# A change to a kernel

A Trainium2 kernel in raw Bass. Each change is traced through the code before it is run; then its result is given, and at the end why.

## The inputs

From the reference program:

~~~python
D_MODEL = 2048
BATCH = 1
SEQ = 512
DEPTH = 1
D_MIX = D_MODEL
WIDTH_A = D_MIX // 2
WIDTH_B = D_MIX - WIDTH_A
CHUNK = 128
HEADS_A = 8
DH_A = WIDTH_A // HEADS_A
HEADS_B = 16
DH_B = WIDTH_B // HEADS_B
Q_BLOCK = 128
EPS = 1e-6
SPLIT_SIZES = (WIDTH_A, WIDTH_A, WIDTH_A, WIDTH_B, WIDTH_B, WIDTH_B, WIDTH_B, HEADS_B)
D_IN = sum(SPLIT_SIZES)
DEPTH_2 = 2
GRID_W = 64
CTX_LEN = 256
GLA_HEADS = 4
GLA_DK = 256
GLA_DV = 256
GLA_KEY_W = GLA_HEADS * GLA_DK
GLA_VAL_W = GLA_HEADS * GLA_DV
GLA_GATE_RANK = 16
GLA_TAU = 16.0
GLA_CHUNK = 64
CONV_W = D_MODEL // 2
CONV_K = 3
POOL_W = D_MODEL
POOL_WINDOWS = (2, 4, 8, 16)
POOL_GROUP = POOL_W // len(POOL_WINDOWS)
E_SIZES = (GLA_KEY_W, GLA_VAL_W, GLA_GATE_RANK, GLA_GATE_RANK, GLA_KEY_W, GLA_VAL_W,
           CONV_W, CONV_W, CONV_W, CONV_W)
E_IN = sum(E_SIZES)
E_STATE_COLS = GLA_KEY_W + GLA_VAL_W + 2 * GLA_GATE_RANK
E_MIX = GLA_VAL_W + CONV_W
O_IN = 2 * POOL_W
LN_EPS = 1e-5
_drawn_inputs = setup_inputs
def setup_inputs(seed=0):
    out = dict(first_inputs(seed))
    for name, value in second_inputs(seed + 1).items():
        if name != "x":
            out[name + "_2"] = value
    return out
def setup_inputs(seed=0):
    import zlib
    import numpy as np
    out = dict(_drawn_inputs(seed))
    spreads = {}
    factors = {'b_ada': 4.917,
     'ln_v_b': 8.0,
     'ctx_2': 8.0,
     'c_ctx_2': 8.0,
     'b_ada_2': 6.424,
     'w_gate_f_2': 8.0,
     'b_gate_f_2': 8.0,
     'w_gate_b_2': 8.0,
     'b_gate_b_2': 8.0,
     'gla_norm_w_2': 47.913,
     'pool_scale_2': 46.305}
    for name, (base, spread) in spreads.items():
        noise = np.random.default_rng([zlib.crc32(name.encode()), seed]).standard_normal(out[name].shape)
        drawn = base * np.exp(spread * noise) if base else spread * noise
        out[name] = jnp.asarray(drawn.astype(out[name].dtype))
    for name, factor in factors.items():
        out[name] = (out[name] * factor).astype(out[name].dtype)
    return out
~~~

## The kernel

This version passes the check below. Parts that the changes do not touch are left out, as marked.

~~~python
import numpy as np
import concourse.bass as bass
from concourse import mybir
P = 128
D = 2048
S = 512
SC = 256
KT = D // P
GC = 512
NT = S // P
NTC = SC // P
EPS, LN_EPS = 1e-6, 1e-5
ALPHA = float(np.float32(4.0 ** 0.25))
TAU = 16.0
HEADS_A, HEADS_B, DH_B = 8, 16, 64
# ... lines 16 to 18 left out
RING = 4
RAW = 4
NEG = -1.0e30
B1, E_IN = "w_in", "w_in_e_2"
def plan():
    g = []
    def add(name, w, col, n, mode, operand, kt=KT, tile0=0, tok=S, width=GC):
# ... lines 26 to 49 left out
    for i in range(4):
        g.append(dict(name="pool", i=i, n=4, w=f"w_pool_2.{i}", col=0, width=GC, mode="T", operand=6,
                      kt=4, tile0=4 * i, tok=S, part=None))
    add("wo3", "w_out_o_2", 0, 4, "T", 7)
    first = {}
    kc = 0
    for n, x in enumerate(g):
        x["kc"] = kc
# ... lines 58 to 69 stand in the diff
N_START = 8
# ... lines 71 to 78 left out
T_LEVEL = [2 if n % 3 == 2 and n < 12 else 1 for n in range(2 * len(LEVELS))]
# ... lines 80 to 92 stand in the diff
AT_RT, AT_WG, AT_VE, AT_ST, AT_VH, AT_G, AT_E, AT_M, AT_AM, AT_R, AT_QB = (
# ... lines 94 to 98 left out
class Build:
    def __init__(self, nc, A, out):
# ... lines 101 to 106 left out
        self.Y = sb("Y", [P, KT, S])
        self.w_raw = sb("w_raw", [P, RAW, 2, GC])
        self.w_hi = sb("w_hi", [P, RING, GC], f32r)
        self.w_lo = sb("w_lo", [P, RING, GC], f32r)
        self.a_raw = sb("a_raw", [P, 2, 2, GC])
        self.acc = sb("acc", [P, 2, 2, GC])
# ... lines 113 to 117 left out
        self.small = sb("small", [P, 96])
        self.arena = sb("arena", [P, ARENA])
        self.ps = nc.alloc_psum_tensor("ps", [P, 8, GC], f32)
        c = self.const
        self.ident, self.ones = c[:, 0:P], c[:, P:2 * P]
# ... lines 123 to 127 left out
        self.f_sp = nc.dram_tensor("f_spill", (HEADS_B, S), f32, kind="Internal").ap()
        self.s_sp = nc.dram_tensor("state_spill", (P, GLA_HEADS, 4 * DK), f32, kind="Internal").ap()
        self.c_sp = nc.dram_tensor("conv_spill", (P, 2 * GLA_HEADS, 4 * S), f32, kind="Internal").ap()
        self.sems = {}
        self.bank_free = [self.sem("even_banks_free"), self.sem("odd_banks_free")]
        self.w_in = [self.sem(f"weights_in_{i}") for i in range(RAW)]
        self.a_in = [self.sem(f"modulation_in_{i}") for i in range(2)]
        self.start_in = [self.sem(f"start_in_{i}") for i in range(8)]
    def at(self, word, *shape):
        n = 1
        for k in shape:
            n *= k
        assert word + n <= ARENA, (word, shape)
        v = self.arena[:, word:word + n]
        if len(shape) == 2:
            v = v.rearrange("p (a b) -> p a b", a=shape[0])
        if len(shape) == 3:
            v = v.rearrange("p (a b c) -> p a b c", a=shape[0], b=shape[1])
        return v
    def sem(self, name):
        if name not in self.sems:
            self.sems[name] = self.nc.alloc_semaphore(name)
        return self.sems[name]
    def weight(self, g):
        name, _, part = g["w"].partition(".")
        w = self.A[name]
        w = w[0, int(part)] if part else w[0]
        return w.rearrange("(k p) n -> p k n", p=P)
def ordinal(n):
    return sum(x["part"] is not None for x in GROUPS[:n])
# ... lines 158 to 160 left out
def tmp_uses(n):
    return sum(x["name"] in TMP_USERS for x in GROUPS[:n])
def sync_program(B, sp):
    A, sem, at = B.A, B.sem, B.at
    rows = B.Y[:, 15, :].rearrange("p (r c) -> p r c", c=P)
# ... lines 166 to 195 left out
        pair, kt = divmod(n, KT)
# ... lines 197 to 208 left out
        sp.wait_ge(sem("scaled"), 4 * (m + 1))
# ... lines 210 to 212 left out
        slot = (g["kc"] // 2 + m) % RAW
        if g["kc"] + 2 * m >= 2 * RAW:
            sp.wait_ge(sem("lo_done"), r * 8 + (g["kc"] + 2 * m - 2 * RAW + 2))
        tiles = slice(2 * m, 2 * m + 2) if isinstance(r, int) else bass.ds(r * 8 + 2 * m, 2)
        sp.dma_start(B.w_raw[:, slot, :, 0:g["width"]],
                     B.weight(g)[:, tiles, g["col"]:g["col"] + g["width"]]).then_inc(B.w_in[slot], 16)
    def modulation(n, m):
        part, o = GROUPS[n]["part"], ordinal(n)
# ... lines 221 to 226 left out
            sp.wait_ge(sem("part_tile"), KT * o + 2 * m - 2)
        sp.dma_start(B.a_raw[:, m % 2, :, :], src[:, 2 * m:2 * m + 2, c:c + GC]).then_inc(B.a_in[m % 2], 16)
    def stream(n, middle=None):
        pairs = GROUPS[n]["kt"] // 2
        before = n and GROUPS[n - 1]["part"] is not None
        if GROUPS[n]["part"] is None and not before and not middle and pairs == 8 and GROUPS[n]["name"] != "egb":
            with sp.Fori(0, 2) as r:
                for m in range(4):
                    weights(n, m, r)
            return
        for m in range(pairs):
            weights(n, m)
            if GROUPS[n]["name"] == "egb":
                conv_loads(GROUPS[n]["i"], m)
            if m < LAG and before and not (middle and m == 2):
                modulation(n - 1, 8 - LAG + m)
            if middle and m == 1:
                if before:
                    modulation(n - 1, 7)
                middle()
            if m >= LAG:
                modulation(n, m - LAG)
    def residual(n):
        i = GROUPS[n]["i"]
        if i == 0:
            if GROUPS[n]["name"] == "wo2":
                sp.wait_ge(sem("conv_done"), 8)
            sp.wait_ge(sem("spilled"), 16 * (1 + ("wo1", "wo2", "wo3").index(GROUPS[n]["name"])))
            sp.wait_ge(B.bank_free[(n - 1) % 2], (n - 1) // 2 + 1)
# ... lines 256 to 270 stand in the diff
        sp.dma_start(B.s_sp.rearrange("p h w -> p (h w)"), at(AT_STO, 1, 4096)[:, 0, :]).then_inc(sem("states_spilled"), 16)
    def head_loads(i):
        at_int = isinstance(i, int)
        gate_weights(B, sp, at(AT_WG, 2, DK), slice(0, DK) if at_int else bass.ds(i * DK, DK), sem("head_in"))
        sp.dma_start(at(AT_ST, 1, 4 * DK)[:, 0, :], B.s_sp[:, i, :] if at_int else
                     B.s_sp[:, bass.ds(i, 1), :].rearrange("p o w -> p (o w)")).then_inc(sem("head_in"), 16)
    def beside_store(k, i):
        sp.wait_ge(sem("beside_left"), i * 8 + (4 * k + 8))
        rows = B.c_sp[:, 2 * i + k, :] if isinstance(i, int) else \
            B.c_sp[:, bass.ds(i * 2 + k, 1), :].rearrange("p o w -> p (o w)")
        sp.dma_start(rows, B.a_raw[:, :, :, :].rearrange("p a b c -> p (a b c)")).then_inc(sem("beside_stored"), 16)
    def head_turn(i):
        g = GROUPS[FIRST["beside"]]
        for m in range(KT):
            slot = (g["kc"] // 2 + m) % RAW
            sp.wait_ge(sem("lo_done"), i * 32 + (g["kc"] + 2 * m - 2 * RAW + 2))
            col = g["col"] + m // 8 * GC
# ... lines 288 to 302 left out
    def conv_loads(i, m):
# ... lines 304 to 308 left out
        if 0 <= j < 8:
            if j >= CONV_SLOTS:
                sp.wait_ge(sem("conv_done"), j - CONV_SLOTS + 1)
# ... lines 312 to 318 stand in the diff
    sp.dma_start(at(AT_BS, 1, HEADS_A * P)[:, 0, :],
                 A["b_s"].rearrange("o h t -> o (h t)").to_broadcast([P, HEADS_A * P])).then_inc(sem("bs_in"), 16)
    names = [x["name"] for x in GROUPS]
    for n, name in enumerate(names):
        g = GROUPS[n]
        if name == "beside":
            if g["i"] == 0:
# ... lines 326 to 331 stand in the diff
            for r, v in enumerate(("ln_v_g", "ln_v_b")):
                sp.dma_start(at(TMP, 2, 1024)[:, r, :], A[v].to_broadcast([P, 1024])).then_inc(sem("ln_rows_in"), 16)
        stream(n, middles.get(n))
        if name == "q" and g["i"] == 0:
            sp.wait_ge(sem("f_summed"), 1)
            sp.dma_start(B.f_sp, B.arena[96:112, AT_F:AT_F + S]).then_inc(sem("f_spilled"), 16)
            sp.wait_ge(sem("f_spilled"), 16)
            for b in range(NT):
                sp.dma_start(at(AT_FQ, NT, HEADS_B)[:, b, :],
                             B.f_sp[:, b * P:(b + 1) * P].rearrange("h p -> p h")).then_inc(sem("f_cols_in"), 16)
# ... lines 342 to 360 left out
    pair, kt = divmod(n, KT)
    return 34 * pair + 2 + 2 * (kt + 1)
def pool_program(B, pool):
    nc, sem, at = B.nc, B.sem, B.at
# ... lines 365 to 377 left out
def scalar_program(B, act):
    nc, sem, at, ps, Y = B.nc, B.sem, B.at, B.ps, B.Y
    ACT = mybir.ActivationFunctionType
    f32 = mybir.dt.float32
    Act = nc.scalar.activation
    def high_tile(c, width):
        raw, fill = c // 2 % RAW, c // (2 * RAW)
        if c % 2 == 0:
            act.wait_ge(B.w_in[raw], 16 * (fill + 1))
# ... lines 387 to 396 stand in the diff
                    if t % 2 == 0:
                        act.wait_ge(B.w_in[raw], r * 16 + 16 * (t // (2 * RAW) + 1))
                    act.wait_ge(sem("w_used"), r * 8 + (t - RING + 1))
# ... lines 400 to 410 stand in the diff
            for j in range(8):
                if CONV_AT[j] == (GROUPS[n]["i"], t):
                    act.wait_ge(sem(f"conv_in_{j}"), 16)
                    x = at(AT_CONV, CONV_SLOTS, 4, S)[:, j % CONV_SLOTS, 3, :]
                    Act(x, x, ACT.Silu).then_inc(sem("conv_gate"), 1)
    def split_hi(operand, src, tok=S, tiles=KT, ready=None):
        if operand:
            last = max(x["kc"] + x["kt"] for x in GROUPS if x["operand"] == operand - 1)
# ... lines 419 to 424 stand in the diff
            return at(TMP, 4, S)[:, t % 4, 0:tok]
        split_hi(operand, src, tok)
    def from_y(operand, first=0, tiles=KT):
# ... lines 428 to 457 left out
            last.then_inc(sem("scaled"), 1)
# ... lines 459 to 461 left out
    Act(B.vec[:, 0:48], B.vec[:, 0:48], ACT.Silu).then_inc(sem("vec_ready"), 1)
    for t in range(KT):
# ... lines 464 to 477 stand in the diff
        else:
            ahead(n)
        bank = 4 * (n % 2)
        free = B.bank_free[n % 2]
        if name not in DVE_EVAC:
            act.wait_ge(sem("w_used"), g["kc"] + g["kt"])
        banks = ps[:, bank:bank + 4, :]
# ... lines 485 to 504 left out
        if name == "v":
            Act(at(AT_V, NT, 1024)[:, :, i * GC:(i + 1) * GC], banks, ACT.Copy).then_inc(free, 1)
            if i == 1:
# ... lines 508 to 518 stand in the diff
            from_y(1)
        if name == "wo1" and i == 3:
            from_mod(2, SC)
# ... lines 522 to 555 left out
    for t in range(NT):
        for j in range(4):
# ... lines 558 to 561 left out
            Act(at(AT_OUT, 2, D)[:, t % 2, j * GC:(j + 1) * GC], ps[:, k % 4, :], ACT.Copy).then_inc(sem("out_taken"), 1)
        nc.scalar.drain().then_inc(sem("out_rows"), 1)
CONV_AT = [(0, 9), (0, 12), (0, 15), (1, 1), (1, 4), (1, 7), (1, 10), (1, 13)]
# ... lines 565 to 596 stand in the diff
    Act = nc.scalar.activation
    tc = at(AT_TC, 8, GC)
# ... lines 599 to 601 left out
    Act(tc, tc, ACT.Exp, scale=-1.0)
    nc.scalar.drain()
    Act(tc, tc, ACT.Ln, bias=1.0).then_inc(sem("ctx_log"), 1)
# ... lines 605 to 609 left out
def gla_scalar(B, act):
    nc, sem, at, ps, Y = B.nc, B.sem, B.at, B.ps, B.Y
    ACT = mybir.ActivationFunctionType
    Act = nc.scalar.activation
# ... lines 614 to 616 left out
    first = FIRST["beside"]
    kc = GROUPS[first]["kc"]
# ... lines 619 to 621 left out
    act.wait_ge(sem("part_tile"), KT * ordinal(first))
    with act.Fori(0, GLA_HEADS) as i:
        made = 4
        def high_to(tiles):
            nonlocal made
            while made < tiles:
                c = kc + made
                if c % 2 == 0:
                    act.wait_ge(B.w_in[c // 2 % RAW], i * 64 + 16 * (c // (2 * RAW) + 1))
                act.wait_ge(sem("w_used"), i * 32 + (c - RING + 1))
                Act(B.w_hi[:, c % RING, :], B.w_raw[:, c // 2 % RAW, c % 2, :], ACT.Copy).then_inc(sem("hi_done"), 1)
                made += 1
        def leave(k):
            act.wait_ge(sem("w_used"), i * 32 + (kc + KT * (k + 1)))
# ... lines 636 to 648 left out
        Act(tmp, tmp, ACT.Exp, scale=-1.0)
        high_to(6)
        nc.scalar.drain()
        Act(tmp, tmp, ACT.Ln, bias=1.0).then_inc(sem("g_log"), 1)
# ... lines 653 to 689 left out
def tensor_program(B, pe):
    nc, sem, at, ps, Y = B.nc, B.sem, B.at, B.ps, B.Y
    f32 = mybir.dt.float32
    mm = nc.tensor.matmul
    def turn(out, src, rows=P):
# ... lines 695 to 701 left out
    def tile_products(g, n, slot, t, taken=None, left=None):
        bank = 4 * (n % 2)
        k = g["tile0"] + t
        first, last_t = t == 0, t == g["kt"] - 1
# ... lines 706 to 713 left out
                    pe.wait_ge(sem("part_taken"), taken)
# ... lines 715 to 722 left out
                    pe.wait_ge(sem("part_taken"), taken)
# ... lines 724 to 738 left out
            pe.wait_ge(sem("lo_done"), c(g["kc"] + t + 1, 32))
            pe.wait_ge(sem("op_tile"), KT * g["operand"] + g["tile0"] + t + 1)
            tile_products(g, n, (g["kc"] + t) % RING, t, taken if t == 0 else None).then_inc(sem("w_used"), 1)
            if hook and t == 5:
                o = ordinal(n)
                pe.wait_ge(sem("part_tile"), c(KT * o, 2 * KT))
# ... lines 745 to 761 left out
    rows = Y[:, 15, :].rearrange("p (r c) -> p r c", c=P)
# ... lines 763 to 766 left out
        last = turn(ps[:, 0, r * P:r * P + k], rows[0:k, r, :], k)
# ... lines 768 to 778 left out
        last = turn(ps[:, 5 + h // 4, h % 4 * P:(h % 4 + 1) * P], at(AT_WS_RAW, HEADS_A, P)[:, h, :])
# ... lines 780 to 784 left out
    def run(first, pairs):
        beside = lambda n: [GROUPS[k]["part"] is not None for k in (n - 2, n - 1, n)]
        assert all(beside(first + 2 * k) == beside(first) for k in range(pairs))
        if pairs == 1:
            group(first)
            group(first + 1)
        else:
            with pe.Fori(0, pairs) as r:
                group(first, r)
                group(first + 1, r)
    F = FIRST
    run(F["va"], 1)
    group(F["f"])
# ... lines 798 to 804 stand in the diff
    c_tok = at(AT_CTOK, NTC, D)
    for n in range(F["cr"] - 2, F["cr"]):
        pe.wait_ge(B.bank_free[n % 2], n // 2 + 1)
# ... lines 808 to 825 left out
    run(F["wo2"], 1)
    run(F["wo2"] + 2, 1)
    norm_sums(2)
# ... lines 829 to 835 stand in the diff
    norm_sums(3)
    norm_squares(3)
    for t in range(NT):
        for j in range(4):
            k = 4 * t + j
            pe.wait_ge(sem("scaled"), 4 * 3 + j + 1)
# ... lines 842 to 846 left out
def mixer_tensor(B, pe):
    nc, sem, at, ps, Y = B.nc, B.sem, B.at, B.ps, B.Y
    mm = nc.tensor.matmul
    for n in (FIRST["v"], FIRST["v"] + 1):
        pe.wait_ge(B.bank_free[n % 2], n // 2 + 1)
    pe.wait_ge(sem("part_taken"), ordinal(FIRST["v"] + 1))
    pe.wait_ge(sem("value_normed"), 1)
    pe.wait_ge(sem("ws_masked"), 1)
    for h in range(HEADS_A):
        for b in range(NT):
            last = mm(ps[:, h, b * P:(b + 1) * P], at(AT_VA, NT, 1024)[:, b, h * P:(h + 1) * P],
                      at(AT_WST, HEADS_A, P)[:, h, :], start=True, stop=True)
        last.then_inc(sem("mixing"), 1)
    pe.wait_ge(sem("mixed"), HEADS_A)
# ... lines 861 to 906 stand in the diff
    for d in range(2):
# ... lines 908 to 914 left out
    for d in range(2):
        for t in range(NTC):
            for c in range(2):
                bank = 4 * d + 2 * t + c
# ... lines 919 to 924 left out
    keys, vc = at(AT_TC, 2, 2, 1024), at(AT_VC, NTC, 1024)
# ... lines 926 to 934 left out
    nc, sem, at, ps = B.nc, B.sem, B.at, B.ps
    mm = nc.tensor.matmul
# ... lines 937 to 942 left out
    pe.wait_ge(sem("part_taken"), ordinal(FIRST["ev"] + 1))
    kc = GROUPS[FIRST["beside"]]["kc"]
# ... lines 945 to 951 left out
                pe.wait_ge(sem("lo_done"), i * 32 + (kc + used + 1))
                def left(bank):
                    pe.wait_ge(sem("beside_left"), i * 8 + (4 * k + bank + 1))
                tile_products(g, 0, (kc + used) % RING, t, left=left if t == 0 else None).then_inc(sem("w_used"), 1)
# ... lines 956 to 1020 left out
def vector_program(B, dve):
    nc, sem, at, ps, Y = B.nc, B.sem, B.at, B.ps, B.Y
    ALU, AX = mybir.AluOpType, mybir.AxisListType
    f32 = mybir.dt.float32
    V = nc.vector
    def low_tile(c, width):
        dve.wait_ge(sem("hi_done"), c + 1)
        if c >= RING:
            dve.wait_ge(sem("w_used"), c - RING + 1)
        V.tensor_tensor(B.w_lo[:, c % RING, 0:width], B.w_raw[:, c // 2 % RAW, c % 2, 0:width],
                        B.w_hi[:, c % RING, 0:width].bitcast(f32), ALU.subtract).then_inc(sem("lo_done"), 1)
    def part_tile(n, t, r=0):
        part, o = GROUPS[n]["part"], ordinal(n)
        vectors = [(VEC["c"] if part < 12 else VEC["c2"])] + ([VEC["cc"]] if ctx_part(part) else [])
        dve.wait_ge(B.a_in[t // 2 % 2], r * 32 + 16 * (4 * o + t // 4 + 1))
        if o or t or not isinstance(r, int):
            dve.wait_ge(sem("part_tile"), r * 8 + KT * o + t)
        for v, first in enumerate(vectors):
            col = B.vec[:, first + t:first + t + 1] if isinstance(r, int) else B.vec[:, bass.ds(r * 8 + (first + t), 1)]
            sums = B.acc[:, o % 2, v, :]
# ... lines 1041 to 1054 stand in the diff
                    dve.wait_ge(sem("hi_done"), r * 8 + (x + 1))
                    dve.wait_ge(sem("w_used"), r * 8 + (x - RING + 1))
                    V.tensor_tensor(B.w_lo[:, x % RING, 0:width], B.w_raw[:, x // 2 % RAW, x % 2, 0:width],
                                    B.w_hi[:, x % RING, 0:width].bitcast(f32), ALU.subtract).then_inc(sem("lo_done"), 1)
# ... lines 1059 to 1079 stand in the diff
        x = at(AT_CONV, CONV_SLOTS, 4, S)[:, j % CONV_SLOTS, :, :]
        u, v = (x[:, k, :].rearrange("p (r w) -> p r w", w=GRID_W) for k in (1, 2))
        tap = [B.vec[:, VEC["conv"] + 8 * k + j:VEC["conv"] + 8 * k + j + 1] for k in range(3)]
        V.tensor_tensor(x[:, 1, :], x[:, 1, :], x[:, 2, :], ALU.mult)
        V.tensor_tensor(x[:, 0, :], x[:, 0, :], x[:, 3, :], ALU.mult)
        V.drain()
        V.tensor_scalar(v, u, tap[1], None, ALU.mult)
        V.drain()
        V.scalar_tensor_tensor(out=v[:, :, 1:], in0=u[:, :, :-1], scalar=tap[0], in1=v[:, :, 1:],
                               op0=ALU.mult, op1=ALU.add)
        V.drain()
        V.scalar_tensor_tensor(out=v[:, :, :-1], in0=u[:, :, 1:], scalar=tap[2], in1=v[:, :, :-1],
                               op0=ALU.mult, op1=ALU.add)
        V.drain()
        V.tensor_tensor(Y[:, 8 + j, :], x[:, 2, :], x[:, 0, :], ALU.mult).then_inc(sem("conv_done"), 1)
# ... lines 1095 to 1099 left out
        V.drain().then_inc(sem("part_taken"), 1)
# ... lines 1101 to 1111 left out
    def modulate(operand, shift, scale, src, tok=S, ready=None):
        if operand:
            dve.wait_ge(sem("w_used"), last_use(operand - 1))
# ... lines 1115 to 1120 stand in the diff
                    dve.wait_ge(sem("op_tile"), KT * operand + t - 3)
                if ready:
                    ready(t)
                V.tensor_scalar(buf[:, t % 4, 0:tok], src(t), B.mod[:, scale + t:scale + t + 1],
                                B.mod[:, shift + t:shift + t + 1], ALU.mult, ALU.add).then_inc(sem("modulated"), 1)
            if t >= 2:
                u = t - 2
# ... lines 1128 to 1139 stand in the diff
            dve.wait_ge(sem("summed"), m - 1)
            for j in range(4):
                y = Y[:, 4 * j:4 * j + 4, :]
# ... lines 1143 to 1157 left out
    for pair in range(4):
# ... lines 1159 to 1186 left out
    def scaled(m):
        def ready(t):
            if t % 4 == 0:
# ... lines 1190 to 1208 stand in the diff
        if name in DVE_EVAC:
            dve.wait_ge(sem("w_used"), g["kc"] + g["kt"])
            V.drain()
        if name == "va" and i == 1:
            for k in range(2):
                dve.wait_ge(B.bank_free[(n - 1 + k) % 2], (n - 1 + k) // 2 + 1)
            va = at(AT_VA, NT, 1024)
# ... lines 1216 to 1247 left out
        if name == "v" and i == 1:
            dve.wait_ge(sem("bs_in"), 16)
            for h in range(HEADS_A):
                dve.wait_ge(sem("mixing"), h + 1)
                V.tensor_tensor(Y[:, h, :].rearrange("p (b t) -> p b t", t=P),
# ... lines 1253 to 1263 stand in the diff
            if name == "gb" and i == 1:
# ... lines 1265 to 1299 left out
        if name == "pool":
# ... lines 1301 to 1304 left out
            for t in range(4):
                f = 4 * i + t
                last = V.scalar_tensor_tensor(out=Y[:, f, :], in0=ps[:, bank + t, :],
                                              scalar=B.vec[:, VEC["pool_s"] + f:VEC["pool_s"] + f + 1],
                                              in1=at(AT_GATE, KT, S)[:, f, :], op0=ALU.mult, op1=ALU.mult)
# ... lines 1310 to 1335 stand in the diff
                V.tensor_tensor(diag, diag, B.causal, ALU.add)
                V.drain()
# ... lines 1338 to 1352 stand in the diff
    V = nc.vector
    dve.wait_ge(sem("ctx_log"), 1)
    tc, la, kc = at(AT_TC, 8, GC), at(AT_LAC, 8, GC), at(AT_KC, NTC, 1024)
    for b in range(0, 8, 4):
        V.scalar_tensor_tensor(out=la[:, b:b + 4, :], in0=ps[:, b:b + 4, :], scalar=0.0, in1=tc[:, b:b + 4, :],
                               op0=ALU.min, op1=ALU.subtract)
# ... lines 1359 to 1366 left out
def gla_vector(B, dve):
    nc, sem, at, ps, Y = B.nc, B.sem, B.at, B.ps, B.Y
    ALU = mybir.AluOpType
    V = nc.vector
# ... lines 1371 to 1377 left out
    kc = GROUPS[FIRST["beside"]]["kc"]
    dve.sem_inc(sem("heads_done"), 1)
    with dve.Fori(0, GLA_HEADS) as i:
        made = 4
        def low_to(tiles):
            nonlocal made
            while made < tiles:
                c = kc + made
                dve.wait_ge(sem("hi_done"), i * 32 + (c + 1))
                dve.wait_ge(sem("w_used"), i * 32 + (c - RING + 1))
                V.tensor_tensor(B.w_lo[:, c % RING, :], B.w_raw[:, c // 2 % RAW, c % 2, :],
                                B.w_hi[:, c % RING, :].bitcast(mybir.dt.float32), ALU.subtract)\
                    .then_inc(sem("lo_done"), 1)
                made += 1
# ... lines 1392 to 1394 left out
        V.scalar_tensor_tensor(out=tmp, in0=ps[:, 4:8, :], scalar=0.0, in1=tmp, op0=ALU.min, op1=ALU.subtract)
# ... lines 1396 to 1423 left out
            dve.sem_inc(sem("vector_passed"), 1)
# ... lines 1425 to 1486 left out
    nc, sem, at, Y = B.nc, B.sem, B.at, B.Y
    ALU = mybir.AluOpType
    V = nc.vector
# ... lines 1490 to 1509 left out
        last = V.scalar_tensor_tensor(out=out[:, :, r, :], in0=out[:, :, r, :], scalar=1.0 / (b - a),
                                      in1=g[:, :, r, :], op0=ALU.mult, op1=ALU.subtract)
# ... lines 1512 to 1561 left out
~~~

## The check

Each version is built for the chip and then run in the instruction-level simulator with its race detector on. The run must end, and the outputs must be finite and agree with the reference within bounds. A version can fail by a data race, a semaphore race, a deadlock, NaN or inf, wrong values, a read of memory that it has not written, or a refusal by the build. The simulator fills memory that was never written with NaN and refuses most reads of bytes that still belong to an earlier tile.

## Change 1, to the kernel above

~~~diff
--- before.py
+++ after.py
@@ -58,12 +58,12 @@
         kc += x["kt"]
         first.setdefault(x["name"], n)
     total = kc
-    n0, n1, n2 = first["va"], first["r"], first["wo2"]
-    for j in range(16):
-        g[n0 + j]["part"] = 8 + j
-    for j in range(6):
-        g[n1 + j]["part"] = 24 + j
-        g[n2 + j]["part"] = 30 + j
+    part = 8
+    for start, count in ((first["va"], 8), (first["gb"], 5), (first["ck"], 1), (first["r"], 6),
+                         (first["egb"] + 1, 8)):
+        for j in range(count):
+            g[start + j]["part"] = part
+            part += 1
     return g, first, total
 GROUPS, FIRST, CHUNKS = plan()
 DVE_EVAC = ("wo1", "wo2", "wo3", "xp", "pool")
@@ -80,13 +80,21 @@
 T_CROSS, T_TAKEN, T_OUT = 4, 1, 1
 T_HEAD = T_ENTER + T_LOGIT + T_DIAGONAL
 assert T_HEAD + sum(T_LEVEL) + T_CROSS + T_TAKEN + T_OUT == 2 * KT
+def first_use(operand):
+    return next(n for n, x in enumerate(GROUPS) if x["operand"] == operand)
+def early(n):
+    if n and GROUPS[n - 1]["operand"] == GROUPS[n]["operand"]:
+        return 0
+    return min(GROUPS[n]["kt"], KT - 4)
+def attention_first(k):
+    return FIRST[("ua", "ga")[k]]
 def level_tiles(n):
     return T_HEAD + sum(T_LEVEL[:n + 1]) if n >= 0 else T_HEAD + n + 1
 N_CONST = 7 * P + S
 TMP = 0
 AT_X_TOK, AT_START, AT_WS_RAW = 0, 8192, 16384
 AT_VA, AT_K, AT_V, AT_WST, AT_BS, AT_F, AT_FQ = 2048, 6144, 10240, 14336, 15360, 16384, 16896
-AT_NEGF, AT_LOGIT, AT_PT, AT_OTOK, AT_KST, AT_QST = 2048, 3072, 4096, 5120, 5632, 0
+AT_NEGF, AT_LOGIT, AT_PT, AT_OTOK, AT_QST, AT_KST = 2048, 3072, 4096, 5120, 14336, 15360
 AT_XRES, AT_SQ, AT_RSTD = 2048, 4096, 8192
 AT_CTOK, AT_KC, AT_VC, AT_RC, AT_WGC = 8704, 8704, 10752, 12800, 13056
 AT_LAC, AT_TC, AT_STO = 0, 4096, 13056
@@ -256,15 +264,22 @@
         else:
             sp.wait_ge(B.bank_free[(n - 1) % 2], (n - 1) // 2 + 1)
         sp.dma_start(at(AT_XRES, 4, S), B.x_sp[:, 4 * i:4 * i + 4, :]).then_inc(sem("residual_in"), 16)
-    def attention_loads():
-        sp.wait_ge(sem("mixed"), HEADS_A)
-        for h in range(2):
-            sp.dma_start(at(AT_NEGF, 2, S)[:, h, :], B.f_sp[h:h + 1, :].to_broadcast([P, S])).then_inc(B.sem(f"f_row_in_{h}"), 16)
-        with sp.Fori(1, HEADS_B // 2) as i:
-            for h in range(2):
-                sp.wait_ge(sem("logits"), i * 8 + (4 * h - 4))
-                sp.dma_start(at(AT_NEGF, 2, S)[:, h, :],
-                             B.f_sp[bass.ds(i * 2 + h, 1), :].to_broadcast([P, S])).then_inc(B.sem(f"f_row_in_{h}"), 16)
+    def attention_turn(r, k):
+        g = GROUPS[attention_first(k)]
+        def f_row(q, h):
+            sp.wait_ge(sem("logits"), r * 16 + (32 * k + 8 * q + 4 * h + 4))
+            sp.dma_start(at(AT_NEGF, 2, S)[:, h, :],
+                         B.f_sp[bass.ds(r * 4 + (8 * k + 2 * q + h), 1), :].to_broadcast([P, S]))\
+                .then_inc(B.sem(f"f_row_in_{h}"), 16)
+        for m in range(KT // 2):
+            slot = (g["kc"] // 2 + m) % RAW
+            sp.wait_ge(sem("lo_done"), r * 16 + (g["kc"] + 2 * m - 2 * RAW + 2))
+            sp.dma_start(B.w_raw[:, slot, :, :],
+                         B.weight(g)[:, 2 * m:2 * m + 2, bass.ds(r * GC + g["col"], GC)]).then_inc(B.w_in[slot], 16)
+            if m in (2, 4):
+                f_row(0, m // 2 - 1)
+            if m in (6, 7):
+                f_row(1, m - 6)
     def state_stores():
         spill_stream(1)
         sp.wait_ge(sem("states_out"), 1)
@@ -312,7 +327,7 @@
             src = B.c_sp.rearrange("p (v h) (t s) -> p v (h t) s", v=4, t=4)
             sp.dma_start(at(AT_CONV, CONV_SLOTS, 4, S)[:, j % CONV_SLOTS, :, :], src[:, :, j, :])\
                 .then_inc(B.sem(f"conv_in_{j}"), 16)
-    middles = {FIRST["ua"]: attention_loads, FIRST["r"]: state_stores,
+    middles = {FIRST["r"]: state_stores,
                FIRST["xp"]: lambda: spill_stream(2)}
     sp.wait_ge(sem("masks_made"), 1)
     sp.wait_ge(sem("acc_step"), start_step(63))
@@ -326,6 +341,11 @@
                 head_turn(0)
                 with sp.Fori(1, GLA_HEADS) as i:
                     head_turn(i)
+            continue
+        if name in ("ua", "ga"):
+            if g["i"] == 0:
+                with sp.Fori(0, 2) as r:
+                    attention_turn(r, name == "ga")
             continue
         if name == "va" and g["i"] == 1:
             sp.wait_ge(sem("op_tile"), KT)
@@ -387,10 +407,17 @@
         if c >= RING:
             act.wait_ge(sem("w_used"), c - RING + 1)
         Act(B.w_hi[:, c % RING, 0:width], B.w_raw[:, raw, c % 2, 0:width], ACT.Copy).then_inc(sem("hi_done"), 1)
+    def step(n, t):
+        c, k, width = GROUPS[n]["kc"], GROUPS[n]["kt"], GROUPS[n]["width"]
+        after = GROUPS[n + 1]["width"] if n + 1 < len(GROUPS) else 0
+        if t < k - 4:
+            high_tile(c + 4 + t, width)
+        elif after:
+            high_tile(c + 4 + t, after)
     def ahead(n):
         c, k, width = GROUPS[n]["kc"], GROUPS[n]["kt"], GROUPS[n]["width"]
         after = GROUPS[n + 1]["width"] if n + 1 < len(GROUPS) else 0
-        if k == KT and after == width:
+        if k == KT and after == width and not early(n):
             with act.Fori(0, 2) as r:
                 for t in range(c + 4, c + 12):
                     raw = t // 2 % RAW
@@ -400,11 +427,8 @@
                     Act(B.w_hi[:, t % RING, 0:width], B.w_raw[:, raw, t % 2, 0:width],
                         ACT.Copy).then_inc(sem("hi_done"), 1)
         else:
-            for t in range(c + 4, c + k):
-                high_tile(t, width)
-            if after:
-                for t in range(c + k, c + k + 4):
-                    high_tile(t, after)
+            for t in range(early(n), k):
+                step(n, t)
     def conv_ahead(n):
         for t in range(KT):
             high_tile(GROUPS[n]["kc"] + 4 + t, GC)
@@ -419,6 +443,8 @@
             act.wait_ge(sem("w_used"), last)
         for t in range(tiles):
             Act(B.op_hi[:, t, 0:tok], src(t), ACT.Copy).then_inc(sem("op_high"), 1)
+            if 4 <= t < 4 + early(first_use(operand)):
+                step(first_use(operand), t - 4)
     def from_mod(operand, tok=S):
         def src(t):
             act.wait_ge(sem("modulated"), modulated(operand) + t + 1)
@@ -464,14 +490,18 @@
         act.wait_ge(sem("turned"), t + 1)
         Act(Y[:, t, :], ps[:, 1 + t % 4, :], ACT.Copy).then_inc(sem("x_turned"), 1)
     norm(0)
-    from_mod(0)
     for s in range(4):
         high_tile(s, GC)
+    from_mod(0)
     for n, g in enumerate(GROUPS):
         name, i = g["name"], g["i"]
         if name == "beside":
             if i == 0:
                 gla_scalar(B, act)
+            continue
+        if name in ("ua", "ga"):
+            if i == 0:
+                attention_scalar(B, act, name == "ga")
             continue
         if name == "egb":
             conv_ahead(n)
@@ -508,11 +538,9 @@
                 nc.scalar.drain()
                 act.wait_ge(sem("value_normed"), 1)
                 act.wait_ge(sem("mixing"), HEADS_A)
-                attention_scalar(B, act)
         if name in TMP_USERS:
-            if tmp_uses(n):
-                act.wait_ge(sem("tmp_free"), tmp_uses(n))
-            Act(at(TMP, 4, S), banks, ACT.Gelu if name == "ua" else ACT.Silu).then_inc(sem("tmp_full"), 1)
+            act.wait_ge(sem("tmp_free"), tmp_uses(n) + 1)
+            Act(at(TMP, 4, S), banks, ACT.Silu).then_inc(sem("tmp_full"), 1)
             nc.scalar.drain().then_inc(free, 1)
         if name == "gb" and i == 1:
             act.wait_ge(sem("mixer_out"), 1)
@@ -565,32 +593,58 @@
 MOD_OPERANDS = {0: 0, 2: 16, 3: 32, 5: 48}
 def modulated(operand):
     return MOD_OPERANDS[operand]
-def attention_scalar(B, act):
+def attention_scalar(B, act, k):
     nc, sem, at, ps, Y = B.nc, B.sem, B.at, B.ps, B.Y
     ACT = mybir.ActivationFunctionType
     Act = nc.scalar.activation
     logit, p_t = at(AT_LOGIT, 2, S), at(AT_PT, 2, S)
-    act.sem_inc(sem("p_taken"), 2)
-    act.sem_inc(sem("o_taken"), 1)
-    with act.Fori(0, HEADS_B // 2) as i:
-        act.wait_ge(sem("scores"), i * 8 + 1)
+    kc = GROUPS[attention_first(k)]["kc"]
+    if not k:
+        act.sem_inc(sem("p_taken"), 1)
+        act.sem_inc(sem("gate_left"), 4)
+    with act.Fori(0, 2) as i:
+        made = 4
+        def high_to(tiles):
+            nonlocal made
+            while made < tiles:
+                c = kc + made
+                if c % 2 == 0:
+                    act.wait_ge(B.w_in[c // 2 % RAW], i * 32 + 16 * (c // (2 * RAW) + 1))
+                act.wait_ge(sem("w_used"), i * 16 + (c - RING + 1))
+                Act(B.w_hi[:, c % RING, :], B.w_raw[:, c // 2 % RAW, c % 2, :], ACT.Copy).then_inc(sem("hi_done"), 1)
+                made += 1
+        act.wait_ge(sem("scores"), i * 16 + (32 * k + 1))
         act.sem_inc(sem("scalar_passed"), 1)
-        Act(at(AT_QST, 1, S), Y[:, bass.ds(i + 8, 1), :], ACT.Copy).then_inc(sem("staged"), 1)
-        Act(at(AT_KST, 1, S), at(AT_K, 8, S)[:, bass.ds(i, 1), :], ACT.Copy).then_inc(sem("staged"), 1)
-        for u in range(9):
-            if u < 8:
+        Act(at(AT_QST, 2, S), Y[:, bass.ds(i * 2 + (4 * k + 8), 2), :], ACT.Copy).then_inc(sem("staged"), 1)
+        Act(at(AT_KST, 2, S), at(AT_K, 8, S)[:, bass.ds(i * 2 + 4 * k, 2), :], ACT.Copy).then_inc(sem("staged"), 1)
+        for u in range(17):
+            if u < 16:
                 w = P * (u % 4 + 1)
-                act.wait_ge(sem("logits"), i * 8 + u + 1)
+                act.wait_ge(sem("logits"), i * 16 + (32 * k + u + 9))
                 Act(logit[:, u % 2, 0:w], logit[:, u % 2, 0:w], ACT.Exp, bias=B.small[:, 8 + u % 2:9 + u % 2],
                     accum_out=B.small[:, 16 + u:17 + u]).then_inc(sem("probs"), 1)
+            if u == 11:
+                pair_out(B, act, i, k, 0)
             if u >= 1:
                 w = P * ((u - 1) % 4 + 1)
-                act.wait_ge(sem("p_turned"), i * 8 + u + 2)
-                act.wait_ge(sem("pv"), i * 8 + u)
-                Act(p_t[:, (u - 1) % 2, 0:w], ps[:, 2 + (u - 1) % 2, 0:w], ACT.Copy).then_inc(sem("p_taken"), 1)
-        act.wait_ge(sem("o_turned"), i + 2)
-        act.sem_inc(sem("scalar_passed"), 1)
-        Act(Y[:, bass.ds(i + 8, 1), :], ps[:, 6:7, :], ACT.Copy).then_inc(sem("o_taken"), 1)
+                act.wait_ge(sem("p_turned"), i * 16 + (32 * k + u + 2))
+                act.wait_ge(sem("pv"), i * 16 + (32 * k + u))
+                Act(p_t[:, (u - 1) % 2, 0:w], ps[:, 6, 0:w], ACT.Copy).then_inc(sem("p_taken"), 1)
+            high_to(u + 3)
+        high_to(20)
+        pair_out(B, act, i, k, 1)
+        act.wait_ge(sem("w_used"), i * 16 + (kc + KT))
+        act.wait_ge(sem("tmp_free"), i + (2 * k + 1))
+        for b in range(4):
+            Act(at(TMP, 4, S)[:, b, :], ps[:, b, :], ACT.Silu if k else ACT.Gelu).then_inc(sem("gate_left"), 1)
+        nc.scalar.drain().then_inc(sem("tmp_full"), 1)
+    for n in range(2):
+        nc.scalar.drain().then_inc(B.bank_free[n], 1)
+def pair_out(B, act, i, k, q):
+    act.wait_ge(B.sem("o_turned"), i * 2 + (4 * k + q + 3))
+    act.sem_inc(B.sem("scalar_passed"), 1)
+    B.nc.scalar.activation(B.Y[:, bass.ds(i * 2 + (4 * k + q + 8), 1), :], B.ps[:, 6:7, :],
+                           mybir.ActivationFunctionType.Copy).then_inc(B.sem("o_taken"), 1)
 def context_scalar(B, act):
     nc, sem, at, ps = B.nc, B.sem, B.at, B.ps
     ACT = mybir.ActivationFunctionType
@@ -798,7 +852,9 @@
     run(F["q"], 2)
     run(F["v"], 1)
     mixer_tensor(B, pe)
-    run(F["ua"], 3)
+    attention_tensor(B, pe, 0, tile_products)
+    attention_tensor(B, pe, 1, tile_products)
+    run(F["gb"], 1)
     run(F["wo1"], 1)
     run(F["wo1"] + 2, 1)
     pe.wait_ge(sem("ctx_in"), 16)
@@ -829,7 +885,8 @@
     norm_squares(2)
     run(F["xp"], 1)
     run(F["xp"] + 2, 1)
-    run(F["xp"] + 4, 2)
+    run(F["gt"], 1)
+    run(F["gt"] + 2, 1)
     for i in range(4):
         group(F["pool"] + i)
     run(F["wo3"], 2)
@@ -861,46 +918,63 @@
     pe.sem_inc(sem("scores"), 1)
     pe.sem_inc(sem("pv"), 2)
     pe.sem_inc(sem("p_turned"), 2)
-    pe.sem_inc(sem("o_turned"), 1)
-    q, k, v = at(AT_QST, S), at(AT_KST, S), at(AT_V, NT, 1024)
-    logit, p_t, o_tok = at(AT_LOGIT, 2, S), at(AT_PT, 2, S), at(AT_OTOK, NT, P)
-    with pe.Fori(0, HEADS_B // 2) as i:
-        pe.wait_ge(sem("staged"), i * 2 + 2)
-        for s in range(10):
-            if s < 8:
-                half, b = s // 4, s % 4
+    pe.sem_inc(sem("o_turned"), 2)
+def attention_tensor(B, pe, k, tile_products):
+    nc, sem, at, ps = B.nc, B.sem, B.at, B.ps
+    mm = nc.tensor.matmul
+    queries, keys, v = at(AT_QST, 2, S), at(AT_KST, 2, S), at(AT_V, NT, 1024)
+    logit, p_t, o_tok = at(AT_LOGIT, 2, S), at(AT_PT, 2, S), at(AT_OTOK, 2, NT, P)
+    g = GROUPS[attention_first(k)]
+    with pe.Fori(0, 2) as i:
+        def tile(t):
+            pe.wait_ge(sem("lo_done"), i * 16 + (g["kc"] + t + 1))
+            def left(bank):
+                pe.wait_ge(sem("gate_left"), i * 4 + (8 * k + bank + 1))
+            tile_products(g, 0, (g["kc"] + t) % RING, t, left=left if t == 0 else None).then_inc(sem("w_used"), 1)
+        def turn_outputs(q):
+            pe.wait_ge(sem("o_scaled"), i * 16 + (32 * k + 8 * q + 10))
+            for b in range(NT):
+                last = nc.tensor.transpose(ps[:, 6, b * P:(b + 1) * P], o_tok[:, q, b, :], B.ident)
+            last.then_inc(sem("o_turned"), 1)
+        pe.wait_ge(sem("staged"), i * 2 + (4 * k + 2))
+        for s in range(18):
+            if s < 16:
+                pair, half, b = s // 8, s // 4 % 2, s % 4
                 rows = slice(DH_B * half, DH_B * (half + 1))
-                pe.wait_ge(sem("score_slots"), i * 8 + s + 1)
-                last = mm(ps[:, s % 2, 0:P * (b + 1)], q[rows, b * P:(b + 1) * P], k[rows, 0:P * (b + 1)],
-                          start=True, stop=True)
-                last.then_inc(sem("scores"), 1)
-            if 1 <= s < 9:
-                u = s - 1
-                pe.wait_ge(sem("probs"), i * 8 + u + 1)
-                pe.wait_ge(sem("p_taken"), i * 8 + u + 1)
-                for c in range(u % 4 + 1):
-                    last = nc.tensor.transpose(ps[:, 2 + u % 2, c * P:(c + 1) * P], logit[:, u % 2, c * P:(c + 1) * P],
-                                               B.ident)
-                last.then_inc(sem("p_turned"), 1)
+                pe.wait_ge(sem("score_slots"), i * 16 + (32 * k + s + 1))
+                mm(ps[:, 4 + s % 2, 0:P * (b + 1)], queries[rows, pair, b * P:(b + 1) * P],
+                   keys[rows, pair, 0:P * (b + 1)], start=True, stop=True).then_inc(sem("scores"), 1)
             if s >= 2:
                 u = s - 2
-                pe.wait_ge(sem("p_taken"), i * 8 + u + 3)
-                pe.wait_ge(sem("o_scaled"), i * 8 + u + 1)
+                pe.wait_ge(sem("p_taken"), i * 16 + (32 * k + u + 2))
+                pe.wait_ge(sem("o_scaled"), i * 16 + (32 * k + u + 2))
                 for c in range(u % 4 + 1):
-                    last = mm(ps[:, 4 + u % 2, 0:DH_B], p_t[:, u % 2, c * P:(c + 1) * P],
-                              v[:, c, bass.ds(i * P + DH_B * (u // 4), DH_B)], start=c == 0, stop=c == u % 4)
+                    last = mm(ps[:, 7, DH_B * (u % 2):DH_B * (u % 2 + 1)], p_t[:, u % 2, c * P:(c + 1) * P],
+                              v[:, c, bass.ds(i * 2 * P + (P * (4 * k + u // 8) + DH_B * (u // 4 % 2)), DH_B)],
+                              start=c == 0, stop=c == u % 4)
                 last.then_inc(sem("pv"), 1)
-        pe.wait_ge(sem("o_scaled"), i * 8 + 10)
-        pe.wait_ge(sem("o_taken"), i + 1)
-        for b in range(NT):
-            last = nc.tensor.transpose(ps[:, 6, b * P:(b + 1) * P], o_tok[:, b, :], B.ident)
-        last.then_inc(sem("o_turned"), 1)
-    pe.wait_ge(sem("o_taken"), HEADS_B // 2 + 1)
+            if s == 11:
+                turn_outputs(0)
+                tile(s)
+            if 1 <= s < 17:
+                u = s - 1
+                pe.wait_ge(sem("probs"), i * 16 + (32 * k + u + 1))
+                pe.wait_ge(sem("p_taken"), i * 16 + (32 * k + u + 1))
+                if s == 11:
+                    pe.wait_ge(sem("o_taken"), i * 2 + (4 * k + 1))
+                for c in range(u % 4 + 1):
+                    last = nc.tensor.transpose(ps[:, 6, c * P:(c + 1) * P], logit[:, u % 2, c * P:(c + 1) * P], B.ident)
+                last.then_inc(sem("p_turned"), 1)
+            if s < 16 and s != 11:
+                tile(s)
+        turn_outputs(1)
+        pe.wait_ge(sem("o_taken"), i * 2 + (4 * k + 2))
 def context_tensor(B, pe):
     nc, sem, at, ps = B.nc, B.sem, B.at, B.ps
     mm = nc.tensor.matmul
     for n in (FIRST["cv"], FIRST["cv"] + 1):
         pe.wait_ge(B.bank_free[n % 2], n // 2 + 1)
+    pe.wait_ge(sem("part_taken"), ordinal(FIRST["ck"] + 1))
     pe.wait_ge(sem("ctx_gates_in"), 64)
     pe.wait_ge(sem("normed"), 8)
     r_c, wg = at(AT_RC, SC), at(AT_WGC, 2, 1024)
@@ -1041,14 +1115,30 @@
             last = V.scalar_tensor_tensor(out=sums, in0=B.a_raw[:, t // 2 % 2, t % 2, :], scalar=col, in1=sums,
                                           op0=ALU.mult, op1=ALU.add)
         last.then_inc(sem("part_tile"), 1)
+    def clear_sums(n):
+        if GROUPS[n]["part"] is not None:
+            V.memset(B.acc[:, ordinal(n) % 2, :, :], 0.0)
+            V.drain()
+    def step(n, t):
+        g = GROUPS[n]
+        after = GROUPS[n + 1]["width"] if n + 1 < len(GROUPS) else 0
+        if t < g["kt"] - 4:
+            low_tile(g["kc"] + 4 + t, g["width"])
+        elif after:
+            low_tile(g["kc"] + 4 + t, after)
+        if g["part"] is not None:
+            part_tile(n, t)
+        if g["name"] == "egb":
+            for j in range(8):
+                if CONV_AT[j] == (g["i"], t):
+                    conv_tile(j)
     def ahead(n):
         g = GROUPS[n]
         c, k, width, part = g["kc"], g["kt"], g["width"], g["part"]
         after = GROUPS[n + 1]["width"] if n + 1 < len(GROUPS) else 0
-        if part is not None:
-            V.memset(B.acc[:, ordinal(n) % 2, :, :], 0.0)
-            V.drain()
-        if k == KT and after == width and n > 0:
+        if not early(n):
+            clear_sums(n)
+        if k == KT and after == width and not early(n) and g["name"] != "egb":
             with dve.Fori(0, 2) as r:
                 for t in range(8):
                     x = c + 4 + t
@@ -1059,21 +1149,10 @@
                     if part is not None:
                         part_tile(n, t, r)
         else:
-            for t in range(max(k, 4)):
-                if t < k - 4:
-                    low_tile(c + 4 + t, width)
-                elif after:
-                    low_tile(c + 4 + t, after)
-                if part is not None:
-                    part_tile(n, t)
+            for t in range(early(n), k):
+                step(n, t)
         if n and GROUPS[n - 1]["part"] is not None:
             take_part(GROUPS[n - 1]["part"], ps[:, 4 * ((n + 1) % 2) + 3, :], ordinal(n))
-    def conv_ahead(n):
-        for t in range(KT):
-            low_tile(GROUPS[n]["kc"] + 4 + t, GC)
-            for j in range(8):
-                if CONV_AT[j] == (GROUPS[n]["i"], t):
-                    conv_tile(j)
     def conv_tile(j):
         dve.wait_ge(sem(f"conv_in_{j}"), 16)
         dve.wait_ge(sem("conv_gate"), j + 1)
@@ -1115,6 +1194,8 @@
         buf = at(TMP, 4, S)
         base = modulated(operand)
         V.drain()
+        n = first_use(operand)
+        clear_sums(n)
         for t in range(KT + 2):
             if t < KT:
                 if t >= 4:
@@ -1128,12 +1209,18 @@
                 dve.wait_ge(sem("op_high"), KT * operand + u + 1)
                 dve.wait_ge(sem("modulated"), base + u + 1)
                 split_lo(u, buf[:, u % 4, 0:tok], tok)
+                if 4 <= u < 4 + early(n):
+                    step(n, u - 4)
     def split_y(operand):
         V.drain().then_inc(sem("mixer_out" if operand != 6 else "pooled_all"), 1)
         dve.wait_ge(sem("w_used"), last_use(operand - 1))
+        n = first_use(operand)
+        clear_sums(n)
         for t in range(KT):
             dve.wait_ge(sem("op_high"), KT * operand + t + 1)
             split_lo(t, Y[:, t, :])
+            if 4 <= t < 4 + early(n):
+                step(n, t - 4)
     def norm(m):
         eps = EPS if m < 2 else LN_EPS
         if m >= 2:
@@ -1190,19 +1277,20 @@
                 dve.wait_ge(sem("scaled"), 4 * m + t // 4 + 1)
         return ready
     y_tile = lambda t: Y[:, t, :]
-    modulate(0, 0, 16, y_tile, ready=scaled(0))
     for c in range(4):
         low_tile(c, GC)
+    modulate(0, 0, 16, y_tile, ready=scaled(0))
     for n, g in enumerate(GROUPS):
         name, i = g["name"], g["i"]
         if name == "beside":
             if i == 0:
                 gla_vector(B, dve)
             continue
-        if name == "egb":
-            conv_ahead(n)
-        else:
-            ahead(n)
+        if name in ("ua", "ga"):
+            if i == 0:
+                attention_vector(B, dve, name == "ga")
+            continue
+        ahead(n)
         bank = 4 * (n % 2)
         free = B.bank_free[n % 2]
         banks = ps[:, bank:bank + 4, :]
@@ -1253,11 +1341,12 @@
                                 ps[:, h, :].rearrange("p (b t) -> p b t", t=P),
                                 at(AT_BS, HEADS_A, P)[:, h:h + 1, :].to_broadcast([P, NT, P]), ALU.add)\
                     .then_inc(sem("mixed"), 1)
-            attention_vector(B, dve)
+            V.drain().then_inc(sem("logits"), 8)
+            V.drain().then_inc(sem("tmp_free"), 1)
         if name in TMP_USERS:
             dve.wait_ge(sem("tmp_full"), tmp_uses(n) + 1)
             if name == "gb" and i == 0:
-                dve.wait_ge(sem("o_taken"), HEADS_B // 2 + 1)
+                dve.wait_ge(sem("o_taken"), HEADS_B // 2)
             t = 4 * i + (8 if name == "gb" else 0)
             V.drain()
             V.tensor_tensor(Y[:, t:t + 4, :], Y[:, t:t + 4, :], at(TMP, 4, S), ALU.mult).then_inc(sem("tmp_free"), 1)
@@ -1310,26 +1399,40 @@
             last.then_inc(free, 1)
             if i == 3:
                 split_y(7)
-def attention_vector(B, dve):
-    nc, sem, at, ps = B.nc, B.sem, B.at, B.ps
+def attention_vector(B, dve, k):
+    nc, sem, at, ps, Y = B.nc, B.sem, B.at, B.ps, B.Y
     ALU, AX = mybir.AluOpType, mybir.AxisListType
     V = nc.vector
-    logit, neg_f, f_col, o_tok = at(AT_LOGIT, 2, S), at(AT_NEGF, 2, S), at(AT_FQ, NT, HEADS_B), at(AT_OTOK, NT, P)
-    dve.wait_ge(sem("f_cols_in"), 64)
-    dve.sem_inc(sem("score_slots"), 2)
-    dve.sem_inc(sem("o_scaled"), 2)
-    with dve.Fori(0, HEADS_B // 2) as i:
-        for u in range(10):
-            if u < 8:
+    logit, neg_f, f_col, o_tok = at(AT_LOGIT, 2, S), at(AT_NEGF, 2, S), at(AT_FQ, NT, HEADS_B), at(AT_OTOK, 2, NT, P)
+    kc = GROUPS[attention_first(k)]["kc"]
+    if not k:
+        dve.wait_ge(sem("f_cols_in"), 64)
+        dve.sem_inc(sem("score_slots"), 2)
+        dve.sem_inc(sem("o_scaled"), 2)
+    with dve.Fori(0, 2) as i:
+        made = 4
+        def low_to(tiles):
+            nonlocal made
+            while made < tiles:
+                c = kc + made
+                dve.wait_ge(sem("hi_done"), i * 16 + (c + 1))
+                dve.wait_ge(sem("w_used"), i * 16 + (c - RING + 1))
+                V.tensor_tensor(B.w_lo[:, c % RING, :], B.w_raw[:, c // 2 % RAW, c % 2, :],
+                                B.w_hi[:, c % RING, :].bitcast(mybir.dt.float32), ALU.subtract)\
+                    .then_inc(sem("lo_done"), 1)
+                made += 1
+        for u in range(18):
+            if u < 16:
                 h, b = u // 4, u % 4
                 w = P * (b + 1)
                 if b == 0:
-                    dve.wait_ge(B.sem(f"f_row_in_{h}"), i * 16 + 16)
-                dve.wait_ge(sem("scores"), i * 8 + u + 2)
-                dve.wait_ge(sem("p_turned"), i * 8 + u + 1)
+                    dve.wait_ge(B.sem(f"f_row_in_{h % 2}"), i * 32 + (64 * k + 16 * (h // 2 + 1)))
+                dve.wait_ge(sem("scores"), i * 16 + (32 * k + u + 2))
+                dve.wait_ge(sem("p_turned"), i * 16 + (32 * k + u + 1))
                 L = logit[:, u % 2, 0:w]
-                V.scalar_tensor_tensor(out=L, in0=neg_f[:, h, 0:w], scalar=f_col[:, b, bass.ds(i * 2 + h, 1)],
-                                       in1=ps[:, u % 2, 0:w], op0=ALU.subtract, op1=ALU.add)\
+                V.scalar_tensor_tensor(out=L, in0=neg_f[:, h % 2, 0:w],
+                                       scalar=f_col[:, b, bass.ds(i * 4 + (8 * k + h), 1)],
+                                       in1=ps[:, 4 + u % 2, 0:w], op0=ALU.subtract, op1=ALU.add)\
                     .then_inc(sem("score_slots"), 1)
                 V.drain()
                 diag = logit[:, u % 2, w - P:w]
@@ -1338,15 +1441,21 @@
                 V.tensor_reduce(B.small[:, 8 + u % 2:9 + u % 2], L, AX.X, ALU.max, negate=True)\
                     .then_inc(sem("logits"), 1)
             if u >= 2:
-                k = u - 2
-                dve.wait_ge(sem("probs"), i * 8 + k + 1)
-                V.reciprocal(B.small[:, 24 + k:25 + k], B.small[:, 16 + k:17 + k])
+                o = u - 2
+                dve.wait_ge(sem("probs"), i * 16 + (32 * k + o + 1))
+                V.reciprocal(B.small[:, 32 + o:33 + o], B.small[:, 16 + o:17 + o])
                 V.drain()
-                dve.wait_ge(sem("pv"), i * 8 + k + 3)
-                if k == 0:
-                    dve.wait_ge(sem("o_turned"), i + 1)
-                V.tensor_scalar(o_tok[:, k % 4, DH_B * (k // 4):DH_B * (k // 4 + 1)], ps[:, 4 + k % 2, 0:DH_B],
-                                B.small[:, 24 + k:25 + k], None, ALU.mult).then_inc(sem("o_scaled"), 1)
+                dve.wait_ge(sem("pv"), i * 16 + (32 * k + o + 3))
+                if o % 8 == 0:
+                    dve.wait_ge(sem("o_turned"), i * 2 + (4 * k + o // 8 + 1))
+                V.tensor_scalar(o_tok[:, o // 8, o % 4, DH_B * (o // 4 % 2):DH_B * (o // 4 % 2 + 1)],
+                                ps[:, 7, DH_B * (o % 2):DH_B * (o % 2 + 1)],
+                                B.small[:, 32 + o:33 + o], None, ALU.mult).then_inc(sem("o_scaled"), 1)
+            low_to(u + 3)
+        dve.wait_ge(sem("tmp_full"), i + (2 * k + 1))
+        V.drain()
+        V.tensor_tensor(Y[:, bass.ds(i * 4, 4), :], Y[:, bass.ds(i * 4, 4), :], at(TMP, 4, S), ALU.mult)
+        V.drain().then_inc(sem("tmp_free"), 1)
 def context_vector(B, dve):
     nc, sem, at, ps = B.nc, B.sem, B.at, B.ps
     ALU = mybir.AluOpType
~~~

### Trace

1. Hunks in order.
   - `plan`: the 28 parts move to va×8, gb×5, ck×1, r×6, egb+1×8.
   - Helpers `first_use`, `early`, `attention_first`; `AT_QST` goes to 14336 and `AT_KST` to 15360.
   - Sync: `attention_loads` becomes `attention_turn` (`w_raw`, NEGF, `f_row_in_*`); the ua middle goes, ua/ga streams are skipped.
   - Scalar: `step`, `ahead`, `split_hi` make high tiles early; start order swapped; ua/ga go to `attention_scalar`; `tmp_free` is counted one higher.
   - Attention, on scalar, tensor and vector engines: two heads-pairs a trip, gates in banks 0-3, attention in banks 4-7, new `gate_left`.
   - Tensor: `run` calls for attention and gt; a `part_taken` wait for ck.
   - Vector: `clear_sums`, `step`, egb merged into `ahead`, early low tiles in `modulate` and `split_y`.

2. Parts. 8+5+1+6+8 = 28, as 16+6+6 before. The products before attention run as va2, f1, q and k in two pairs, then v2, so ua = 9 and gb = 13. Parts 8-15 fall on groups 0-7, 16-20 on 13-17. `from_mod(2, SC)` comes at wo1 i=3 (group 18); if the layer's shift and scale are parts 12-19, the last is on group 16 and is taken by `ahead(17)`, in time. For the last layer, parts 24-27 are in the six groups from r and 28-31 on egb1 and wo2 0-2, the last taken by `ahead` of wo2 3.

3. `run` asserts equal `beside` over its pairs. xp 2 now has a part, so gt would differ, and the call is split into two. q at 3 and 5 gives three trues both times. ck carries a part, so a two-pair run across ck and cv would be refused; those call lines are left out and nothing printed shows such a call.

4. Arena. QST needs 2×512 = 1024 words, 14336..15360, over WST; KST 15360..16384, over BS; F starts at 16384. OTOK is 2×4×128 = 1024, 5120..6144, where K begins. Is WST or BS still being read? Scalar waits `scores >= 1`, incremented by the tensor engine only after `mixed >= 8`, and mixed follows both the WST matmuls and the BS adds. Closed.

5. NEGF rows. `logits` starts at 8 through `V.drain().then_inc(sem("logits"), 8)` after the mixed adds, so VA underneath is dead. f_row waits at r=0, k=0: 4, 8, 12, 16. The third reuses slot 0 after 8+4 logits, so head 0 is over. At r=1 the first waits 20 = 8+12, heads 0-2 over; the second 24. k=1 adds 32. Vector waits `i*32 + 64k + 16(h//2+1)`: 16, 32, then 48, 64, then 80. Two DMAs per slot per trip agree.

6. Bank 7 has two column halves and now one bank for all value products. Can the tensor engine write one half while vector reads the other? The product for u waits `o_scaled >= u+2`; the start is 2, so outputs 0..u-1 have all been read. Vector waits `pv >= o+3`, so product o has completed. No overlap.

7. Bank 6 holds probability transposes and output transposes. Transpose u waits `p_taken >= u+1`, start 1, so copies 0..u-1 are done. At s=11 the value product u=9 first waits `p_taken >= 11`, so copy 9 is done before `turn_outputs(0)`; transpose 10 then waits `o_taken >= 1`. At the end product 15 waits 17, `turn_outputs(1)` follows, and `o_taken >= 2` guards the next trip. At i=1 the values are 3 and 4, at k=1 5 and 6. `pair_out` waits `o_turned` at 3, 4, 5...; the start is 2.

8. Does s=11 lock? Scalar at u=11 needs logits 20, so score 11, issued before the turn. The turn needs `o_scaled >= 10`, outputs 0..7, made by vector at u=9. Product 9 needs outputs to 8, made at u=10. Vector at u=11 waits for high tile 13, which scalar makes after `pair_out`; the turn needs neither. Tile 11 needs low tile 11, made at u=9. It proceeds.

9. Weight ring at u: c = kc+u+2 needs `w_used >= kc+u-1`, so tile u-2, at s=u-2. At u=17, c = kc+19 needs kc+16: tile 15 at s=15. Sync m=6 waits kc+6 (made at u=3), m=7 kc+8 (u=5), before the rows needed at u=8 and u=12. At r=1, m=3 waits kc+16, made at u=13. Slots receive 32 per trip, as `i*32` expects.

10. Gate banks: `gate_left` starts 4; trip 1 waits 5..8 after the first evacuation; k=1 waits 9..12, total then 12. `tmp_free` starts at 1, waits 1,2,3,4, then gb waits 5 and 6. `bank_free` gains one per parity per call, replacing two groups: gb0 at 13 needs 6 on the odd side, met by 1,3,5,7,9,11. Banks 4, 5 and 7, read by vector, are covered because the tensor engine itself waits `o_scaled` for all 16.

11. p_t slot reuse: copy u-1 waits `pv >= u`, products 0..u-3 done. o_tok waits `o_turned` 1,2,3,4: the same pair one trip earlier was turned. `small` uses 16..31 and 32..47, within 96; other uses of 32..47 are in lines left out. Gates multiply Y 0-3 and 4-7 for both k, as the old `t = 4*i`; gb waits eight `o_taken`.

12. Early steps. For operand 0, scalar at t=4 makes tile 4 and needs tile 0 used; vector split tile 0 at t=2, and low tiles 0-3 now precede `modulate`. Steps stop at t=11, so only group 0's weights are needed before the sync wait on `op_tile`. For pool, `early` is 4 and the steps make the next group's tiles.

13. `clear_sums` before group 15: ordinal 10, acc 0, last used by ordinal 8, taken in `ahead(14)`. ck: ordinal 13, acc 1, ordinal 11 taken in `ahead(17)`. Its part product shares a bank with the context work; the added `part_taken` wait covers that.

14. egb1 loads parts into `a_raw` after the beside stores, and conv loads share that sync queue. Whether a conv load can hold back a needed part depends on lines left out. The stores and middle of r likewise.

15. Forecast: all printed counts balance and no lock or overlap is found. The riskiest new access is bank 6, shared by two kinds of transpose, closed by `p_taken >= u+2` ahead of the turn and `o_taken` after it. The remaining doubt is the ck run and the conv loads. A pass is expected.

Verdict before the run: it passes the check (chance of passing: 70 in 100).

### Result

The version deadlocked.

~~~text
DeadlockException: Deadlock detected!
simulate(): machine quiescent with 6 timeline(s) still parked — deadlock:
  Core 0: DVE waits for SP, SP waits for DVE.
  The program has branches, so an instruction said to be still to come may never run.
  Core 0: DVE is stuck at I-6575 (EventSemaphore, just before kernel.py:1115): modulation_in_1 (Sem107) is 32 and must be >= 48. SP I-220 (DMACopy, kernel.py:236) would add 16, but comes 3 instructions after I-215, where SP is stuck; 109 more instructions would add to it.
  Core 0: SP is stuck at I-215 (DMACopy, kernel.py:353): op_tile (Sem129) is 15 and must be >= 16. DVE I-6579 (TensorTensor, kernel.py:1187) would add 1, but comes 3 instructions after I-6575, where DVE is stuck; 112 more instructions would add to it.
  Core 0: PL is stuck at I-2321 (Memset, kernel.py:387): odd_banks_free (Sem101) is 0 and must be >= 8. ACT I-2523 (Activation, kernel.py:516) would add 1, but comes 32 instructions after I-2471, where ACT is stuck; 26 more instructions would add to it.
  Core 0: PE is stuck at I-14400 (EventSemaphore, just before kernel.py:780): lo_done (Sem127) is 15 and must be >= 16. DVE I-6582 (TensorTensor, kernel.py:1104) would add 1, but comes 5 instructions after I-6575, where DVE is stuck; 536 more instructions would add to it.
  Core 0: ACT is stuck at I-2471 (EventSemaphore, just before kernel.py:409): weights_in_0 (Sem102) is 32 and must be >= 48. SP I-218 (DMACopy, kernel.py:225) would add 16, but comes 2 instructions after I-215, where SP is stuck; 90 more instructions would add to it.
~~~

## Why change 1 failed

Another version passed the same check. Against the failing version:

~~~diff
--- before.py
+++ after.py
@@ -83,7 +83,7 @@
 def first_use(operand):
     return next(n for n, x in enumerate(GROUPS) if x["operand"] == operand)
 def early(n):
-    if n and GROUPS[n - 1]["operand"] == GROUPS[n]["operand"]:
+    if n and GROUPS[n - 1]["operand"] == GROUPS[n]["operand"] or GROUPS[n]["name"] == "cr":
         return 0
     return min(GROUPS[n]["kt"], KT - 4)
 def attention_first(k):
@@ -347,11 +347,11 @@
                 with sp.Fori(0, 2) as r:
                     attention_turn(r, name == "ga")
             continue
+        stream(n, middles.get(n))
         if name == "va" and g["i"] == 1:
             sp.wait_ge(sem("op_tile"), KT)
             for r, v in enumerate(("ln_v_g", "ln_v_b")):
                 sp.dma_start(at(TMP, 2, 1024)[:, r, :], A[v].to_broadcast([P, 1024])).then_inc(sem("ln_rows_in"), 16)
-        stream(n, middles.get(n))
         if name == "q" and g["i"] == 0:
             sp.wait_ge(sem("f_summed"), 1)
             sp.dma_start(B.f_sp, B.arena[96:112, AT_F:AT_F + S]).then_inc(sem("f_spilled"), 16)
@@ -1453,6 +1453,7 @@
                                 B.small[:, 32 + o:33 + o], None, ALU.mult).then_inc(sem("o_scaled"), 1)
             low_to(u + 3)
         dve.wait_ge(sem("tmp_full"), i + (2 * k + 1))
+        dve.sem_inc(sem("vector_passed"), 1)
         V.drain()
         V.tensor_tensor(Y[:, bass.ds(i * 4, 4), :], Y[:, bass.ds(i * 4, 4), :], at(TMP, 4, S), ALU.mult)
         V.drain().then_inc(sem("tmp_free"), 1)
~~~

The fault is a wait cycle between SP and DVE during the first group's preparation.

The change puts `step(n, u - 4)` inside `modulate`, and `step` calls `part_tile(n, t)`. After `split_lo` of u=14, `op_tile` is 15. `step(0, 10)` makes low tile 14 (`lo_done` 15), and then `part_tile` with t=10 waits on `a_in[1]` for 16·(10//4+1) = 48. That is modulation pair 5.

Pair 5 is issued only in `stream(1)`, through `modulation(n - 1, 8 - LAG + m)` at m=0. SP never enters it: for va i=1 it first executes `sp.wait_ge(sem("op_tile"), KT)`, needing 16. The sixteenth increment is the u=15 split, behind DVE's wait.

In the passing kernel `modulate` contained no `part_tile`, so `op_tile` reached 16 without these loads.

Hunk 2 places `stream(1)` before that wait. Its first waits are then met (`lo_done` >= 10, at most `part_tile` >= 8), so pair 5 arrives. This cures the cycle.

The rule comes from the code: each queue waits for an increment standing behind the other's wait. A chip would hang too, since the Trainium skill's page on debugging hangs lists unsatisfiable semaphore waits as a cause (not run).

The trace in hindsight. Step 12 went wrong: "Steps stop at t=11, so only group 0's weights are needed before the sync wait on `op_tile`." It counted only weight tiles. The new `step` also calls `part_tile(n, t)`, which for t=10 and 11 needs modulation pair 5.

The printed `stream` shows where that pair is issued. A group's last pairs come from the next group's stream, `modulation(n - 1, 8 - LAG + m)`. LAG can be recovered: with a middle, m=2 is skipped and `modulation(n - 1, 7)` replaces it, so 8 - LAG + 2 = 7 and LAG is 3. Pairs 5 to 7 of group 0 therefore lie behind the `op_tile` wait.

Evaluating `16 * (4 * o + t // 4 + 1)` at t=10 would have given the 48 of the message. Step 15's claim that no lock is found falls with it; its remaining doubts were elsewhere.

To carry over. When work is moved earlier into a loop that raises a semaphore, list every DMA that the moved work waits for, and check that the issuing queue does not wait on that semaphore's final value before issuing it. Include loads that a lagged stream issues one group later.
